# A change to a kernel

A Trainium2 kernel in Tile. Each change is traced through the code before it is run; then its result is given, and at the end why.

## The inputs

From the reference program:

~~~python
D_MODEL = 1024
BATCH = 1
SEQ = 256
DEPTH = 2
RET_HEADS = 4
RET_DK = 256
RET_DV = 512
RET_CHUNK = 128
MLA_HEADS = 8
MLA_NOPE = 128
MLA_ROPE = 64
MLA_V = 128
MLA_Q_RANK = 256
MLA_KV_RANK = 256
ATTN_Q_BLOCK = 128
MOBA_HEADS = 16
MOBA_DH = D_MODEL // MOBA_HEADS
MOBA_BLOCK = 256
MOBA_TOPK = 3
MOBA_Q_CHUNK = 32
ROPE_THETA = 10000.0
LN_EPS = 1e-5
RMS_EPS = 1e-6
NEG = -1e30
DN_ALPHA = (2.0 * DEPTH) ** 0.25
DN_BETA = (8.0 * DEPTH) ** -0.25
N_EVEN = (DEPTH + 1) // 2
N_ODD = DEPTH // 2
RET_W = RET_HEADS * RET_DV
MLA_W = MLA_HEADS * MLA_V
MOBA_W = MOBA_HEADS * MOBA_DH
EVEN_SPLITS = (RET_HEADS * RET_DK, RET_HEADS * RET_DK, RET_W, RET_W,
               MLA_Q_RANK, MLA_KV_RANK, MLA_ROPE, MLA_W)
EVEN_IN = sum(EVEN_SPLITS)
ODD_SPLITS = (MOBA_W, MOBA_W, MOBA_W, MOBA_W)
ODD_IN = sum(ODD_SPLITS)
DEPTH_2 = 1
CHUNK = 64
ATT_HEADS = 8
ATT_HEAD_DIM = 64
ATT_WIDTH = ATT_HEADS * ATT_HEAD_DIM
N_PREV_CHUNKS = 8
BAND_CHUNKS = N_PREV_CHUNKS + 1
SSD_CONV = 4
def setup_inputs(seed=0):
    out = dict(first_inputs(seed))
    for name, value in second_inputs(seed + 1).items():
        if name != "x":
            out[name + "_2"] = value
    return out
def setup_inputs(seed=0):
    import zlib
    import numpy as np
    out = dict(_drawn_inputs(seed))
    spreads = {}
    factors = {'q_norm_even': 8.0, 'kv_norm_even': 8.0, 'rel_bias_2': 8.0, 'conv_b_2': 6.454}
    for name, (base, spread) in spreads.items():
        noise = np.random.default_rng([zlib.crc32(name.encode()), seed]).standard_normal(out[name].shape)
        drawn = base * np.exp(spread * noise) if base else spread * noise
        out[name] = __import__('jax').numpy.asarray(drawn.astype(out[name].dtype))
    for name, factor in factors.items():
        out[name] = (out[name] * factor).astype(out[name].dtype)
    return out
~~~

## The kernel

This version passes the check below.

~~~python
import math
from contextlib import ExitStack
import concourse.bass as bass
import concourse.tile as tile
from concourse import mybir
from concourse._compat import with_exitstack
F32 = mybir.dt.float32
F32R = mybir.dt.float32r
I32 = mybir.dt.int32
AF = mybir.ActivationFunctionType
OP = mybir.AluOpType
AX = mybir.AxisListType
PSUM = bass.MemoryType.PSUM
P = 128
S = 256
D = 1024
ALPHA = float((2.0 * 2) ** 0.25)
NEG = -1e30
PI = 3.14159250259399414
TWO_PI_1 = 6.28125
TWO_PI_2 = 0.0019340515136718750
TWO_PI_3 = 2.0 * math.pi - TWO_PI_1 - TWO_PI_2
MAGIC = 12582912.0
C_DECAY = 0
C_CAUSAL = C_DECAY + 4 * 384
C_BAND = C_CAUSAL + 256
C_TRIL = C_BAND + 256
C_UPPER = C_TRIL + 384
C_TOTAL = C_UPPER + 128
E_IDENT = 0
E_INVR = 128
E_INVP = E_INVR + 1
E_ONES = E_INVP + 32
E_TOTAL = E_ONES + 1
@with_exitstack
def kernel_body(ctx: ExitStack, tc: tile.TileContext, a: dict, out: bass.AP):
    nc = tc.nc
    ec = ctx.enter_context
    raw_p = ec(tc.tile_pool(name="raw", bufs=4))
    hi_p = ec(tc.tile_pool(name="hi", bufs=6))
    lo_p = ec(tc.tile_pool(name="lo", bufs=6))
    const = ec(tc.tile_pool(name="const", bufs=1))
    row_p = ec(tc.tile_pool(name="row", bufs=3))
    s4_p = ec(tc.tile_pool(name="s4", bufs=22))
    tmp_p = ec(tc.tile_pool(name="tmp", bufs=8))
    sm_p = ec(tc.tile_pool(name="small", bufs=16))
    mm_p = ec(tc.tile_pool(name="mm", bufs=4, space=PSUM))
    at_p = ec(tc.tile_pool(name="at", bufs=4, space=PSUM))
    V, A, G, T, SY = nc.vector, nc.scalar, nc.gpsimd, nc.tensor, nc.sync
    def mm():
        return mm_p.tile([P, 512], F32, name="mm", tag="mm")
    def at():
        return at_p.tile([P, 512], F32, name="at", tag="at")
    def tmp(name="tmp"):
        return tmp_p.tile([P, 512], F32, name=name, tag="tmp")
    def small(n, name="small"):
        return sm_p.tile([P, n], F32, name=name, tag=f"small{n}", bufs=16 if n <= 6 else 2)
    def s4(name, dt=F32):
        return s4_p.tile([P, 1024], dt, name=name, tag="s4")
    def group(name):
        return tuple(s4(name + x, F32R).rearrange("p (b n) -> p b n", b=4) for x in "hl")
    def f(ap):
        return ap.bitcast(F32)
    cst = const.tile([P, C_TOTAL], F32, name="cst")
    early = const.tile([P, E_TOTAL], F32, name="early")
    ident = early[:, E_IDENT:E_IDENT + 128]
    used = {}
    def unit(name, kb, nb):
        i = used.get(name, 0)
        used[name] = i + 1
        n = kb * nb
        r = raw_p.tile([P, 1024], F32, name="raw", tag="raw")
        h = hi_p.tile([P, 1024], F32R, name="hi", tag="hi")
        l = lo_p.tile([P, 1024], F32R, name="lo", tag="lo")
        SY.dma_start(r[:, :n], a[name][i])
        A.copy(h[:, :n], r[:, :n])
        V.tensor_tensor(l[:, :n], r[:, :n], f(h[:, :n]), op=OP.subtract)
        return (h[:, :n].rearrange("p (k n) -> p k n", k=kb), l[:, :n].rearrange("p (k n) -> p k n", k=kb))
    def mm3(ps, lh, ll, rh, rl, start, stop):
        T.matmul(ps, lh, rh, start=start, stop=False)
        T.matmul(ps, lh, rl, start=False, stop=False)
        T.matmul(ps, ll, rh, start=False, stop=stop)
    def blk(gs, k, sl=slice(0, S)):
        h, l = gs[k // 4]
        return h[:, k % 4, sl], l[:, k % 4, sl]
    def natural(gs, name, n, kbs, chunks=1, us=None):
        K = sum(kbs)
        res = []
        if us is None:
            us = [[unit(name, k, n) for k in kbs] for _ in range(chunks)]
        for u in us:
            res.append([mm(), mm()])
        for t in (0, 1):
            for c in range(chunks):
                ps = res[c][t]
                k = 0
                for (wh, wl), nk in zip(us[c], kbs):
                    for j in range(nk):
                        ah, al = blk(gs, k, slice(t * P, (t + 1) * P))
                        mm3(ps[:, :n], ah, al, wh[:, j], wl[:, j], k == 0, k == K - 1)
                        k += 1
        return res
    def transposed(gs, cols, K):
        ps = mm()
        for b, (wh, wl) in enumerate(cols):
            o = ps[:, b * 256:(b + 1) * 256]
            for k in range(K):
                ah, al = blk(gs, k)
                mm3(o, wh[:, k], wl[:, k], ah, al, k == 0, k == K - 1)
        return ps
    def tblocks(gs, name):
        return transposed(gs, [unit(name, 8, 128) for _ in range(2)], 8)
    def split_T(src, g, t, nblk=4, rev=False):
        pt = at()
        for b in range(nblk):
            T.transpose(pt[:, b * P:(b + 1) * P], src[:, b * P:(b + 1) * P], ident)
        pv = pt[:, :nblk * P].rearrange("p (b n) -> p b n", b=nblk)
        if rev:
            pv = pv[:, :, ::-1]
        sl = slice(t * P, (t + 1) * P)
        A.copy(g[0][:, :nblk, sl], pv)
        V.tensor_tensor(g[1][:, :nblk, sl], pv, f(g[0][:, :nblk, sl]), op=OP.subtract)
    def rsq(dst, src):
        G.tensor_tensor(dst, src, mhalf[:, :1].to_broadcast(list(src.shape)), op=OP.pow)
    mhalf = const.tile([P, 1], F32, name="mhalf")
    G.memset(mhalf, -0.5)
    warm = const.tile([P, 1], F32, name="warm")
    A.activation(warm, mhalf, AF.Sin)
    xf = [s4("xTf") for _ in range(2)]
    xT = [group("x") for _ in range(2)]
    def load_x(i):
        o = slice(2 * (i % 2), 2 * (i % 2) + 2)
        r = xf[i // 2].rearrange("p (b n) -> p b n", b=4)[:, o]
        SY.dma_start(r, a["xT"][i].rearrange("p (b n) -> p b n", b=2))
        g = xT[i // 2]
        A.copy(g[0][:, o], r)
        V.tensor_tensor(g[1][:, o], r, f(g[0][:, o]), op=OP.subtract)
    first = []
    for i in range(4):
        load_x(i)
        first.append(unit("w_rv", 2, 512))
    posT_i = tmp_p.tile([P, 512], I32, name="posT_i", tag="tmp")[:, :S]
    posN_i = const.tile([P, 2], I32, name="posN_i")
    A.dma_start(posT_i, a["pos"].to_broadcast([P, S]))
    A.dma_start(posN_i, a["pos"].rearrange("o (t p) -> p (o t)", p=P))
    A.dma_start(early, a["early"])
    mla_g = const.tile([P, 2, 2], F32, name="mla_g")
    A.dma_start(mla_g, a["mla_g"])
    posT = tmp("posT")
    V.tensor_copy(posT[:, :S], posT_i)
    posN = small(2, "posN")
    V.tensor_copy(posN, posN_i)
    ang = tmp("ang")
    V.tensor_scalar(ang[:, :S], posT[:, :S], early[:, E_INVR:E_INVR + 1], None, op0=OP.mult)
    for t in range(2):
        V.tensor_scalar(ang[:, S + 32 * t:S + 32 * t + 32], early[:, E_INVP:E_INVP + 32], posN[:, t:t + 1], None,
                        op0=OP.mult)
    NA = S + 64
    trig = const.tile([P, 2, NA], F32, name="trig")
    for which in range(2):
        q = tmp("turns")
        V.tensor_scalar(q[:, :NA], ang[:, :NA], 1.0 / (2.0 * math.pi), 0.25 * which, op0=OP.mult, op1=OP.add)
        V.tensor_scalar(q[:, :NA], q[:, :NA], MAGIC, MAGIC, op0=OP.add, op1=OP.subtract)
        r = tmp("red")
        V.scalar_tensor_tensor(r[:, :NA], q[:, :NA], -TWO_PI_1, ang[:, :NA], op0=OP.mult, op1=OP.add)
        V.scalar_tensor_tensor(r[:, :NA], q[:, :NA], -TWO_PI_2, r[:, :NA], op0=OP.mult, op1=OP.add)
        V.scalar_tensor_tensor(r[:, :NA], q[:, :NA], -TWO_PI_3, r[:, :NA], op0=OP.mult, op1=OP.add)
        V.tensor_scalar(r[:, :NA], r[:, :NA], 0.5 * math.pi * which, PI, op0=OP.add, op1=OP.min)
        V.tensor_scalar(r[:, :NA], r[:, :NA], -PI, None, op0=OP.max)
        A.activation(trig[:, which], r[:, :NA], AF.Sin)
    sinT, cosT = trig[:, 0, :S], trig[:, 1, :S]
    def sinN(t):
        return trig[:, 0, S + 32 * t:S + 32 * t + 32]
    def cosN(t):
        return trig[:, 1, S + 32 * t:S + 32 * t + 32]
    def bc(ap, n):
        return ap.unsqueeze(1).to_broadcast([ap.shape[0], n, ap.shape[1]])
    def rope_nat(dst, ps, H, cos, sin):
        n = H * 64
        p4 = ps[:, :n].rearrange("p (h d) -> p h d", d=32)
        x = tmp("ropec")
        y = tmp("ropes")
        x4 = x[:, :n].rearrange("p (h d) -> p h d", d=32)
        y4 = y[:, :n].rearrange("p (h d) -> p h d", d=32)
        V.tensor_tensor(x4, p4, bc(cos, 2 * H), op=OP.mult)
        V.tensor_tensor(y4, p4, bc(sin, 2 * H), op=OP.mult)
        d4 = dst.rearrange("p (h c d) -> p h c d", c=2, d=32)
        xv = x[:, :n].rearrange("p (h c d) -> p h c d", c=2, d=32)
        yv = y[:, :n].rearrange("p (h c d) -> p h c d", c=2, d=32)
        V.tensor_tensor(d4[:, :, 0], xv[:, :, 0], yv[:, :, 1], op=OP.subtract)
        V.tensor_tensor(d4[:, :, 1], yv[:, :, 0], xv[:, :, 1], op=OP.add)
    def softmax_T(ps, bias, scale):
        sc = tmp("sc")
        mx = small(2, "mx")
        sm = small(2, "sm")
        for t, w in ((0, slice(0, 128)), (1, slice(128, 384))):
            V.tensor_tensor_reduce(out=sc[:, w], in0=ps[:, w], in1=bias(t), op0=OP.add, op1=OP.max, scale=1.0,
                                   scalar=NEG, accum_out=mx[:, t:t + 1])
        nm = small(2, "nm")
        V.tensor_scalar(nm, mx, -scale, None, op0=OP.mult)
        for t, w in ((0, slice(0, 128)), (1, slice(128, 384))):
            A.activation(sc[:, w], sc[:, w], AF.Exp, bias=nm[:, t:t + 1], scale=scale, accum_out=sm[:, t:t + 1])
        ri = small(2, "ri")
        V.reciprocal(ri, sm)
        pt = at()
        for b in range(3):
            T.transpose(pt[:, b * P:(b + 1) * P], sc[:, b * P:(b + 1) * P], ident)
        pT = tmp("pT")
        A.copy(pT[:, :384], pt[:, :384])
        return pT, ri
    def gate(gs, name, src):
        for t, ps in enumerate(natural(gs, name, 512, [2] * 4)[0]):
            z = tmp("silu")
            A.activation(z, ps, AF.Silu)
            V.tensor_tensor(src[t], src[t], z, op=OP.mult)
    def ret_v(h, us=None):
        v = s4("rv").rearrange("p (t n) -> p t n", t=2)
        for t, ps in enumerate(natural(xT, "w_rv", 512, [2] * 4, us=us)[0]):
            A.copy(v[:, t], ps)
        return v
    rv = {0: ret_v(0, [first])}
    cq = []
    ssq = const.tile([P, 4], F32, name="ssq")
    rs = const.tile([P, 4], F32, name="rs")
    for i in range(2):
        ps = tblocks(xT, "w_mqkv")
        c = tmp("c")
        sq = tmp("sq")
        p3 = ps.rearrange("p (b n) -> p b n", b=2)
        c3 = c.rearrange("p (b n) -> p b n", b=2)
        A.activation(sq, ps, AF.Square)
        for b in range(2):
            V.tensor_scalar(c3[:, b], p3[:, b], mla_g[:, i, b:b + 1], None, op0=OP.mult)
        chl = s4("chl", F32R).rearrange("p (x b n) -> p x b n", x=2, b=2)
        A.copy(chl[:, 0], c3)
        V.tensor_tensor(chl[:, 1], c3, f(chl[:, 0]), op=OP.subtract)
        cq.append([(chl[:, 0], chl[:, 1])])
        s3 = sq.rearrange("p (b n) -> p b n", b=2)
        pss = at()
        for t in range(2):
            for b in range(2):
                T.matmul(pss[:, t:t + 1], s3[:, b, t * P:(t + 1) * P], early[:, E_ONES:E_ONES + 1], start=b == 0,
                         stop=b == 1)
        V.tensor_scalar(ssq[:, 2 * i:2 * i + 2], pss[:, 0:2], 1.0 / 256, 1e-6, op0=OP.mult, op1=OP.add)
    rsq(rs, ssq)
    prb = at()
    for j in range(4):
        T.matmul(prb[:, j * P:(j + 1) * P], rs[:, j:j + 1].to_broadcast([P, P]), ident, start=True, stop=True)
    mis = s4("mis")
    rsB = mis[:, 0:512].rearrange("p (i n) -> p i n", i=2)
    kpeT = mis[:, 512:768]
    A.copy(rsB, prb.rearrange("p (i n) -> p i n", i=2))
    for t, ps in enumerate(natural(xT, "w_mkr", 64, [8])[0]):
        kp = tmp("kp")
        rope_nat(kp[:, 0:64], ps, 1, cosN(t), sinN(t))
        V.tensor_copy(kp[:, 64:128], kp[:, 0:64])
        pt = at()
        T.transpose(pt[:, :P], kp[:, :P], ident)
        V.tensor_copy(kpeT[:, t * P:(t + 1) * P], pt[:, :P])
    def ret_qk(h):
        r = s4("rqk").rearrange("p (i b n) -> p i b n", i=2, b=2)
        for i in range(2):
            ps = tblocks(xT, "w_rqk")
            p3 = ps.rearrange("p (b n) -> p b n", b=2)
            x = tmp("rc")
            y = tmp("rsn")
            x3 = x.rearrange("p (b n) -> p b n", b=2)
            y3 = y.rearrange("p (b n) -> p b n", b=2)
            V.tensor_tensor(x3, p3, bc(cosT, 2), op=OP.mult)
            V.tensor_tensor(y3, p3, bc(sinT, 2), op=OP.mult)
            V.tensor_tensor(r[:, i, 0], x3[:, 0], y3[:, 1], op=OP.subtract)
            V.tensor_tensor(r[:, i, 1], x3[:, 1], y3[:, 0], op=OP.add)
        return r
    catg = []
    def ret_att(h, r, v):
        ps = at()
        for j, (o, q0) in enumerate(((slice(0, 256), 0), (slice(256, 384), 128))):
            for b in range(2):
                T.matmul(ps[:, o], r[:, 1, b, j * P:(j + 1) * P], r[:, 0, b, q0:S], start=b == 0, stop=b == 1)
        sc = tmp("rsc")
        V.tensor_tensor(sc[:, :384], ps[:, :384], cst[:, C_DECAY + 384 * h:C_DECAY + 384 * (h + 1)], op=OP.mult)
        res = s4("ro").rearrange("p (t n) -> p t n", t=2)
        for t in range(2):
            po = at()
            if t == 0:
                T.matmul(po, sc[:, 0:128], v[:, 0], start=True, stop=True)
            else:
                T.matmul(po, sc[:, 128:256], v[:, 0], start=True, stop=False)
                T.matmul(po, sc[:, 256:384], v[:, 1], start=False, stop=True)
            st = small(6, "st")
            V.bn_stats(st, po)
            mv = small(2, "mv")
            V.bn_aggr(mv, st)
            rr = small(2, "rr")
            V.tensor_scalar(rr[:, 0:1], mv[:, 1:2], 1e-5, None, op0=OP.add)
            rsq(rr[:, 0:1], rr[:, 0:1])
            V.scalar_tensor_tensor(rr[:, 1:2], mv[:, 0:1], -1.0, rr[:, 0:1], op0=OP.mult, op1=OP.mult)
            A.activation(res[:, t], po, AF.Identity, bias=rr[:, 1:2], scale=rr[:, 0:1])
        return [res[:, 0], res[:, 1]]
    rqk = {0: ret_qk(0)}
    SY.dma_start(cst, a["cst"])
    qn, kn = [], []
    for i, (nm, dst) in enumerate((("w_uqn", qn), ("w_ukn", kn))):
        for c in range(2):
            d = s4("qkn").rearrange("p (h n) -> p h n", h=4)
            dst.append(d)
            wh, wl = unit(nm, 2, 512)
            for e in range(2):
                cols = [(wh[:, :, (2 * e + b) * P:(2 * e + b + 1) * P], wl[:, :, (2 * e + b) * P:(2 * e + b + 1) * P])
                        for b in range(2)]
                ps = transposed(cq[i], cols, 2)
                V.tensor_tensor(d[:, 2 * e:2 * e + 2], ps.rearrange("p (b n) -> p b n", b=2), bc(rsB[:, i], 2),
                                op=OP.mult)
    qpeT = s4("qpeT").rearrange("p (b n) -> p b n", b=4)
    for t, ps in enumerate(natural(cq[0], "w_uqp", 512, [2])[0]):
        tr = small(64, "tr")
        V.tensor_scalar(tr[:, 0:32], cosN(t), rs[:, t:t + 1], None, op0=OP.mult)
        V.tensor_scalar(tr[:, 32:64], sinN(t), rs[:, t:t + 1], None, op0=OP.mult)
        qp = tmp("qp")
        rope_nat(qp, ps, 8, tr[:, 0:32], tr[:, 32:64])
        pt = at()
        for b in range(4):
            T.transpose(pt[:, b * P:(b + 1) * P], qp[:, b * P:(b + 1) * P], ident)
        A.copy(qpeT[:, :, t * P:(t + 1) * P], pt.rearrange("p (b n) -> p b n", b=4))
    vm = [s4("vm") for _ in range(2)]
    for c in range(2):
        for t, ps in enumerate(natural(cq[1], "w_uv", 512, [2])[0]):
            A.activation(vm[t][:, c * 512:(c + 1) * 512], ps, AF.Copy, scale=rs[:, 2 + t:3 + t])
    def causal(t):
        return cst[:, C_CAUSAL + 128:C_CAUSAL + 256] if t == 0 else cst[:, C_CAUSAL:C_CAUSAL + 256]
    def mla_head(h):
        ps = at()
        pr = slice(64 * (h % 2), 64 * (h % 2) + 64)
        qh, kh = qn[h // 4][:, h % 4], kn[h // 4][:, h % 4]
        for t, o, ks in ((0, slice(0, 128), 128), (1, slice(128, 384), 256)):
            q = slice(t * P, (t + 1) * P)
            T.matmul(ps[:, o], qh[:, q], kh[:, :ks], start=True, stop=False)
            T.matmul(ps[:, o], qpeT[pr, h // 2, q], kpeT[pr, :ks], start=False, stop=True)
        pT, ri = softmax_T(ps, causal, float(192 ** -0.5))
        po = at()
        vs = slice(h * P, (h + 1) * P)
        T.matmul(po[:, 0:128], pT[:, 0:128], vm[0][:, vs], start=True, stop=True)
        T.matmul(po[:, 128:256], pT[:, 128:256], vm[0][:, vs], start=True, stop=False)
        T.matmul(po[:, 128:256], pT[:, 256:384], vm[1][:, vs], start=False, stop=True)
        for t in range(2):
            V.tensor_scalar(mo[t][:, vs], po[:, t * P:(t + 1) * P], ri[:, t:t + 1], None, op0=OP.mult)
    def nat_T(src):
        g = group("cat")
        for t in range(2):
            split_T(src[t], g, t)
        catg.append(g)
    def cols(x, c):
        return [y[:, c * 512:(c + 1) * 512] for y in x]
    rqk[1] = ret_qk(1)
    rv[1] = ret_v(1)
    mo = [s4("mo") for _ in range(2)]
    for h in range(8):
        mla_head(h)
    ro = {}
    for h in range(4):
        if h >= 2:
            rqk[h] = ret_qk(h)
            rv[h] = ret_v(h)
        ro[h] = ret_att(h, rqk.pop(h), rv.pop(h))
    for c in range(2):
        gate(xT, "w_mg", cols(mo, c))
        nat_T(cols(mo, c))
    for h in range(4):
        gate(xT, "w_rg", ro[h])
        nat_T(ro.pop(h))
    def row(src):
        r = row_p.tile([P, D], F32, name="row", tag="row")
        A.dma_start(r, src.to_broadcast([P, D]))
        return r
    def out_proj(gs, name, nk, skew=4):
        acc = [[mm(), mm()] for _ in range(2)]
        tail = []
        def go(u, k, t, cs=(0, 1)):
            wh, wl = u
            ah, al = blk(gs, k, slice(t * P, (t + 1) * P))
            for c in cs:
                w = slice(c * 512, (c + 1) * 512)
                mm3(acc[t][c], ah, al, wh[:, 0, w], wl[:, 0, w], k == 0, k == nk - 1)
        for k in range(nk):
            u = unit(name, 1, 1024)
            if k < nk - skew:
                go(u, k, 0)
                go(u, k, 1)
            else:
                tail.append((u, k))
        for t in range(2):
            for c in range(2):
                for u, k in tail:
                    go(u, k, t, (c,))
            yield t, acc[t]
    def norm_stats(x):
        st = small(12, "st2")
        for c in range(2):
            V.bn_stats(st[:, 6 * c:6 * c + 6], x[:, c * 512:(c + 1) * 512])
        mv = small(2, "mv2")
        V.bn_aggr(mv, st.rearrange("p (c s) -> p c s", c=2))
        rr = small(1, "rr2")
        V.tensor_scalar(rr, mv[:, 1:2], 1e-5, None, op0=OP.add)
        rsq(rr, rr)
        return mv, rr
    def rms_scale(x):
        ss = small(2, "ss")
        for c in range(2):
            j = tmp("junk")
            A.activation(j, x[:, c * 512:(c + 1) * 512], AF.Square, accum_out=ss[:, c:c + 1])
        rr = small(1, "rr2")
        V.tensor_tensor(rr, ss[:, 0:1], ss[:, 1:2], op=OP.add)
        V.tensor_scalar(rr, rr, 1.0 / D, 1e-5, op0=OP.mult, op1=OP.add)
        rsq(rr, rr)
        return rr
    def new_nat(nm):
        return [s4(nm) for _ in range(2)]
    def post_ln(gen, xres, g, b, dst, post):
        for t, acc in gen:
            d = dst[t]
            for c in range(2):
                w = slice(c * 512, (c + 1) * 512)
                V.scalar_tensor_tensor(d[:, w], xres[t][:, w], ALPHA, acc[c], op0=OP.mult, op1=OP.add)
            mv, rr = norm_stats(d)
            for c in range(2):
                w = slice(c * 512, (c + 1) * 512)
                V.scalar_tensor_tensor(d[:, w], d[:, w], mv[:, 0:1], g[:, w], op0=OP.subtract, op1=OP.mult)
                V.scalar_tensor_tensor(d[:, w], d[:, w], rr, b[:, w], op0=OP.mult, op1=OP.add)
            post(t)
    xn = new_nat("xn")
    for t in range(2):
        A.dma_start(xn[t], a["x"][t * P:(t + 1) * P, :])
    g0, b0 = row(a["ln_g"][0:1]), row(a["ln_b"][0:1])
    x1 = new_nat("x1")
    x1T = [group("x1T") for _ in range(2)]
    def post0(t):
        for c in range(2):
            split_T(x1[t][:, c * 512:(c + 1) * 512], x1T[c], t)
    post_ln(out_proj(catg, "w_oe", 24), xn, g0, b0, x1, post0)
    bqT, bkT = [], []
    bv = [s4("bv") for _ in range(2)]
    catg = []
    def moba_proj(c):
        for dst in (bqT, bkT):
            d = s4("bqk").rearrange("p (b n) -> p b n", b=4)
            dst.append(d)
            for t, ps in enumerate(natural(x1T, "w_bqk", 512, [2] * 4)[0]):
                rp = tmp("rp")
                rope_nat(rp, ps, 8, cosN(t), sinN(t))
                pt = at()
                for b in range(4):
                    T.transpose(pt[:, b * P:(b + 1) * P], rp[:, b * P:(b + 1) * P], ident)
                A.copy(d[:, :, t * P:(t + 1) * P], pt.rearrange("p (b n) -> p b n", b=4))
        for t, ps in enumerate(natural(x1T, "w_bv", 512, [2] * 4)[0]):
            A.copy(bv[t][:, c * 512:(c + 1) * 512], ps)
    def head64(h, qT, kT, v, bias, scale):
        pr = slice(64 * (h % 2), 64 * (h % 2) + 64)
        q, k = qT[h // 8][pr, h // 2 % 4], kT[h // 8][pr, h // 2 % 4]
        ps = at()
        T.matmul(ps[:, 0:128], q[:, 0:128], k[:, 0:128], start=True, stop=True)
        T.matmul(ps[:, 128:384], q[:, 128:256], k, start=True, stop=True)
        pT, ri = softmax_T(ps, bias, scale)
        vs = slice(h * 64, (h + 1) * 64)
        po = at()
        T.matmul(po[:, 0:64], pT[:, 0:128], v[0][:, vs], start=True, stop=True)
        T.matmul(po[:, 64:128], pT[:, 128:256], v[0][:, vs], start=True, stop=False)
        T.matmul(po[:, 64:128], pT[:, 256:384], v[1][:, vs], start=False, stop=True)
        return po, ri, vs
    def moba_att(g):
        for h in range(8 * g, 8 * g + 8):
            po, ri, vs = head64(h, bqT, bkT, bv, causal, 0.125)
            for t in range(2):
                V.tensor_scalar(bo[t][:, vs], po[:, t * 64:(t + 1) * 64], ri[:, t:t + 1], None, op0=OP.mult)
    bo = [s4("bo") for _ in range(2)]
    moba_proj(0)
    moba_att(0)
    moba_proj(1)
    moba_att(1)
    for c in range(2):
        gate(x1T, "w_bg", cols(bo, c))
        nat_T(cols(bo, c))
    g1, b1 = row(a["ln_g"][1:2]), row(a["ln_b"][1:2])
    x2 = new_nat("x2")
    x2T = [group("x2T") for _ in range(2)]
    wmix = row(a["norm_mix"])
    def post1(t):
        rr = rms_scale(x2[t])
        for c in range(2):
            w = slice(c * 512, (c + 1) * 512)
            hn = tmp("hn")
            V.scalar_tensor_tensor(hn, x2[t][:, w], rr, wmix[:, w], op0=OP.mult, op1=OP.mult)
            split_T(hn, x2T[c], t)
    post_ln(out_proj(catg, "w_oo", 8), x1, g1, b1, x2, post1)
    prm = const.tile([P, 12 * 4 + 12 + 8 + 8 + 16 + 16], F32, name="prm")
    convw = prm[:, 0:48].rearrange("p (c j) -> p c j", c=12)
    convb, dskip, ssdw = prm[:, 48:60], prm[:, 60:68], prm[:, 68:76]
    dtb, alog = prm[:, 76:92], prm[:, 92:108]
    G.dma_start(convw, a["conv_w"])
    G.dma_start(convb, a["conv_b"])
    G.dma_start(dskip, a["d_skip"])
    G.dma_start(ssdw, a["ssd_w"])
    G.dma_start(dtb, a["dt_bias"].to_broadcast([P, 16]))
    G.dma_start(alog, a["a_log"].to_broadcast([P, 16]))
    cv = [s4("cv")]
    cv = [cv[0][:, 0:512], cv[0][:, 512:1024]]
    for t, ps in enumerate(natural(x2T, "w_cv", 512, [2] * 4)[0]):
        A.copy(cv[t], ps)
    dtr = const.tile([P, 2, 16], F32, name="dtr")
    for t, ps in enumerate(natural(x2T, "w_dt", 16, [8])[0]):
        V.tensor_tensor(dtr[:, t], ps[:, :16], dtb, op=OP.add)
    xs = []
    for i in range(6):
        if i % 2 == 0:
            xs.append(s4("xs").rearrange("p (b n) -> p b n", b=4))
        ps = tblocks(x2T, "w_xbc")
        xp = tmp_p.tile([P, 2, S + 3], F32, name="xp", tag="xp", bufs=2)
        G.memset(xp[:, :, 0:3], 0.0)
        A.copy(xp[:, :, 3:], ps.rearrange("p (b n) -> p b n", b=2))
        yy = tmp("cy")
        for b in range(2):
            c = 2 * i + b
            y = yy[:, b * S:(b + 1) * S]
            V.tensor_scalar(y, xp[:, b, 0:S], convw[:, c, 0:1], convb[:, c:c + 1], op0=OP.mult, op1=OP.add)
            for j in range(1, 4):
                V.scalar_tensor_tensor(y, xp[:, b, j:j + S], convw[:, c, j:j + 1], y, op0=OP.mult, op1=OP.add)
        o = 2 * (i % 2)
        A.activation(xs[i // 2][:, o:o + 2], yy.rearrange("p (b n) -> p b n", b=2), AF.Silu)
    BT = [xs[2][:, 0], xs[2][:, 1]]
    CT = [xs[2][:, 2], xs[2][:, 3]]
    cqT = s4("cqT").rearrange("p (b n) -> p b n", b=4)
    ckT = s4("ckT").rearrange("p (b n) -> p b n", b=4)
    for nm, dst in (("w_cq", cqT), ("w_ck", ckT)):
        for i in range(2):
            ps = tblocks(x2T, nm)
            p3 = ps.rearrange("p (b n) -> p b n", b=2)
            if dst is ckT:
                A.copy(dst[:, 2 * i:2 * i + 2], p3)
            else:
                for t in range(2):
                    w = slice(t * P, (t + 1) * P)
                    A.activation(dst[:, 2 * i:2 * i + 2, w], p3[:, :, w][:, :, ::-1], AF.Copy, scale=0.125)
    def t32(nm):
        return sm_p.tile([P, 32], F32, name=nm, tag="t32", bufs=12)
    def fl(x):
        return x.rearrange("p t h -> p (t h)")
    d0 = fl(dtr)
    ab = t32("ab")
    V.scalar_tensor_tensor(ab, d0, -1.0, d0, op0=OP.mult, op1=OP.min)
    ex = t32("ex")
    A.activation(ex, ab, AF.Exp)
    den = t32("den")
    V.tensor_scalar(den, ex, 2.0, None, op0=OP.add)
    V.reciprocal(den, den)
    ss_ = t32("sden")
    V.tensor_tensor(ss_, ex, den, op=OP.mult)
    s2 = t32("s2")
    V.tensor_tensor(s2, ss_, ss_, op=OP.mult)
    pl = t32("pl")
    V.tensor_scalar(pl, s2, 2.0 / 15, 2.0 / 13, op0=OP.mult, op1=OP.add)
    for n in (11, 9, 7, 5, 3, 1):
        V.tensor_tensor(pl, pl, s2, op=OP.mult)
        V.tensor_scalar(pl, pl, 2.0 / n, None, op0=OP.add)
    V.tensor_tensor(pl, pl, ss_, op=OP.mult)
    dt = t32("dt")
    V.scalar_tensor_tensor(dt, d0, 0.0, pl, op0=OP.max, op1=OP.add)
    eA = small(16, "eA")
    A.activation(eA, alog, AF.Exp)
    aa = t32("aa")
    for t in range(2):
        V.scalar_tensor_tensor(aa[:, 16 * t:16 * t + 16], dt[:, 16 * t:16 * t + 16], -1.0, eA, op0=OP.mult,
                               op1=OP.mult)
    upper = cst[:, C_UPPER:C_UPPER + 128]
    pcs = at()
    for t in range(2):
        T.matmul(pcs[:, 16 * t:16 * t + 16], upper, aa[:, 16 * t:16 * t + 16], start=True, stop=True)
    acs = t32("acs")
    V.tensor_copy(acs, pcs[:, 0:32])
    T.matmul(pcs[:, 32:48], early[:, E_ONES:E_ONES + 1].to_broadcast([P, P]), aa[:, 0:16], start=True, stop=True)
    acx = small(16, "acx")
    V.tensor_tensor(acx, acs[:, 0:16], pcs[:, 32:48], op=OP.subtract)
    cbT = []
    for g in range(2):
        ps = at()
        T.matmul(ps[:, 0:256], BT[g][:, 0:128], CT[g], start=True, stop=True)
        T.matmul(ps[:, 256:384], BT[g][:, 128:256], CT[g][:, 128:256], start=True, stop=True)
        cb = const.tile([P, 384], F32, name=f"cb{g}")
        V.tensor_tensor(cb, ps[:, :384], cst[:, C_TRIL:C_TRIL + 384], op=OP.mult)
        cbT.append(cb)
    Xn = [s4("Xn") for _ in range(2)]
    for t in range(2):
        for g in range(2):
            pt = at()
            for b in range(4):
                T.transpose(pt[:, b * P:(b + 1) * P], xs[g][:, b, t * P:(t + 1) * P], ident)
            V.tensor_tensor(Xn[t][:, g * 512:(g + 1) * 512].rearrange("p (h d) -> p h d", d=64),
                            pt.rearrange("p (h d) -> p h d", d=64),
                            dt[:, 16 * t + 8 * g:16 * t + 8 * g + 8].unsqueeze(2).to_broadcast([P, 8, 64]),
                            op=OP.mult)
    sz = []
    for i in range(4):
        if i % 2 == 0:
            sz.append(s4("sz").rearrange("p (b n) -> p b n", b=4))
        ps = tblocks(x2T, "w_z")
        o = 2 * (i % 2)
        A.activation(sz[i // 2][:, o:o + 2], ps.rearrange("p (b n) -> p b n", b=2), AF.Silu)
    catg = []
    grs = const.tile([P, 4], F32, name="grs")
    for g in range(2):
        yT = s4("yT").rearrange("p (b n) -> p b n", b=4)
        for b in range(4):
            pa = at()
            py = at()
            for e in range(2):
                h = 8 * g + 2 * b + e
                o = e * 256
                for t in range(2):
                    T.matmul(pa[:, o + t * P:o + (t + 1) * P],
                             aa[:, 16 * t + h:16 * t + h + 1].to_broadcast([P, P]), upper, start=True, stop=True)
                m = tmp("m")
                V.tensor_scalar(m[:, 0:128], pa[:, o:o + 128], acs[:, h:h + 1], 0.0, op0=OP.subtract, op1=OP.min)
                V.tensor_scalar(m[:, 128:256], pa[:, o + 128:o + 256], acx[:, h:h + 1], 0.0, op0=OP.subtract,
                                op1=OP.min)
                V.tensor_scalar(m[:, 256:384], pa[:, o + 128:o + 256], acs[:, 16 + h:17 + h], 0.0, op0=OP.subtract,
                                op1=OP.min)
                A.activation(m[:, :384], m[:, :384], AF.Exp)
                V.tensor_tensor(m[:, :384], m[:, :384], cbT[g], op=OP.mult)
                hs = slice(h * 64, (h + 1) * 64)
                oy = py[64 * e:64 * e + 64]
                T.matmul(oy[:, 0:128], Xn[0][:, hs], m[:, 0:128], start=True, stop=True)
                T.matmul(oy[:, 128:256], Xn[0][:, hs], m[:, 128:256], start=True, stop=False)
                T.matmul(oy[:, 128:256], Xn[1][:, hs], m[:, 256:384], start=False, stop=True)
            V.scalar_tensor_tensor(yT[:, b], xs[g][:, b], dskip[:, 4 * g + b:4 * g + b + 1], py[:, 0:256],
                                   op0=OP.mult, op1=OP.add)
            V.tensor_tensor(yT[:, b], yT[:, b], sz[g][:, b], op=OP.mult)
        pss = at()
        for b in range(4):
            sq = tmp("sq")
            A.activation(sq[:, :S], yT[:, b], AF.Square)
            for t in range(2):
                T.matmul(pss[:, 2 * b + t:2 * b + t + 1], sq[:, t * P:(t + 1) * P], early[:, E_ONES:E_ONES + 1],
                         start=True, stop=True)
        sg_ = small(2, "sgn")
        V.tensor_reduce(sg_, pss[:, 0:8].rearrange("p (b t) -> p t b", t=2), op=OP.add, axis=AX.X)
        V.tensor_scalar(sg_, sg_, 1.0 / 512, 1e-5, op0=OP.mult, op1=OP.add)
        rsq(grs[:, 2 * g:2 * g + 2], sg_)
        prb = at()
        for t in range(2):
            T.matmul(prb[:, t * P:(t + 1) * P], grs[:, 2 * g + t:2 * g + t + 1].to_broadcast([P, P]), ident,
                     start=True, stop=True)
        for b in range(4):
            V.scalar_tensor_tensor(yT[:, b], yT[:, b], ssdw[:, 4 * g + b:4 * g + b + 1], prb[:, 0:256],
                                   op0=OP.mult, op1=OP.mult)
        cg = group("cat")
        A.copy(cg[0], yT)
        V.tensor_tensor(cg[1], yT, f(cg[0]), op=OP.subtract)
        catg.append(cg)
    bias = [s4("bias") for _ in range(2)]
    bias = [b.rearrange("p (h n) -> p h n", h=4) for b in bias]
    rb = a["rel_bias"]
    for i in range(2):
        G.dma_start(bias[i], bass.AP(tensor=rb.tensor, offset=rb.offset + 1 + 513 * 4 * i,
                                     ap=[[1, P], [513, 4], [1, 256]]))
        for h in range(4):
            G.tensor_tensor(bias[i][:, h], bias[i][:, h], cst[:, C_BAND:C_BAND + 256], op=OP.add)
    ao = s4("ao").rearrange("p (t n) -> p t n", t=2)
    for h in range(8):
        def bandb(t, h=h):
            return bias[h // 4][:, h % 4, 128:256] if t == 0 else bias[h // 4][:, h % 4, 0:256]
        po, ri, vs = head64(h, [cqT], [ckT], cv, bandb, 1.0)
        for t in range(2):
            A.activation(ao[:, t, vs], po[:, t * 64:(t + 1) * 64], AF.Copy, scale=ri[:, t:t + 1])
    cg = group("cat")
    for t in range(2):
        split_T(ao[:, t], cg, t, rev=True)
    catg.append(cg)
    wmlp = row(a["norm_mlp"])
    h1 = new_nat("h1")
    h1T = [group("h1T") for _ in range(2)]
    rmlp = const.tile([P, 2], F32, name="rmlp")
    for t, acc in out_proj(catg, "w_o2", 12):
        for c in range(2):
            w = slice(c * 512, (c + 1) * 512)
            V.tensor_tensor(h1[t][:, w], acc[c], x2[t][:, w], op=OP.add)
            hn = tmp("hn")
            V.tensor_tensor(hn, h1[t][:, w], wmlp[:, w], op=OP.mult)
            split_T(hn, h1T[c], t)
        rr = rms_scale(h1[t])
        V.tensor_tensor(rmlp[:, t:t + 1], rr, rr, op=OP.mult)
    ffg = []
    for i in range(16):
        ps = tblocks(h1T, "w_f1")
        r = tmp("relu")
        A.activation(r, ps, AF.Relu)
        u = tmp("relu2")
        V.scalar_tensor_tensor(u, ps, 0.0, r, op0=OP.max, op1=OP.mult)
        if i % 2 == 0:
            ffg.append(group("ff"))
        hT, lT = ffg[-1]
        o = slice(2 * (i % 2), 2 * (i % 2) + 2)
        u3 = u.rearrange("p (b n) -> p b n", b=2)
        A.copy(hT[:, o], u3)
        V.tensor_tensor(lT[:, o], u3, f(hT[:, o]), op=OP.subtract)
    wfin = row(a["norm_final"])
    for t, acc in out_proj(ffg, "w_f2", 32):
        for c in range(2):
            w = slice(c * 512, (c + 1) * 512)
            V.scalar_tensor_tensor(h1[t][:, w], acc[c], rmlp[:, t:t + 1], h1[t][:, w], op0=OP.mult, op1=OP.add)
        rr = rms_scale(h1[t])
        for c in range(2):
            w = slice(c * 512, (c + 1) * 512)
            V.scalar_tensor_tensor(h1[t][:, w], h1[t][:, w], rr, wfin[:, w], op0=OP.mult, op1=OP.mult)
            SY.dma_start(out[t * P:(t + 1) * P, w], h1[t][:, w])
def _units(np, M, kbs, col_sets):
    res = []
    for cols in col_sets:
        k = 0
        for kb in kbs:
            blk = M[k * 128:(k + kb) * 128][:, cols]
            nb = blk.shape[1]
            res.append(blk.reshape(kb, 128, nb).transpose(1, 0, 2).reshape(128, kb * nb))
            k += kb
    return np.ascontiguousarray(np.stack(res))
def _consts(np):
    c = np.zeros((128, C_TOTAL), np.float32)
    i = np.arange(128)
    for h in range(4):
        lg = math.log(1.0 - 2.0 ** (-5.0 - h))
        o = C_DECAY + 384 * h
        rel = (np.arange(256)[None, :] - i[:, None]).astype(np.float64)
        d = np.where(rel >= 0, np.exp(lg * np.maximum(rel, 0.0)), 0.0) / 16.0
        c[:, o:o + 256] = d
        c[:, o + 256:o + 384] = d[:, :128]
    causal = np.where(i[None, :] <= i[:, None], 0.0, NEG)
    c[:, C_CAUSAL + 128:C_CAUSAL + 256] = causal
    c[:, C_BAND + 128:C_BAND + 256] = np.where(i[None, :] // 64 <= (127 - i[:, None]) // 64, 0.0, NEG)
    tri = (i[:, None] <= i[None, :]).astype(np.float32)
    c[:, C_TRIL:C_TRIL + 128] = tri
    c[:, C_TRIL + 128:C_TRIL + 256] = 1.0
    c[:, C_TRIL + 256:C_TRIL + 384] = tri
    c[:, C_UPPER:C_UPPER + 128] = tri
    lin = np.linspace(0.0, 1.0, 128, dtype=np.float32)
    e = np.zeros((128, E_TOTAL), np.float32)
    e[:, E_IDENT:E_IDENT + 128] = np.eye(128)
    e[:, E_INVR] = np.float32(1.0) / np.power(np.float32(10000.0), lin)
    ex = np.arange(0, 64, 2, dtype=np.float32) / np.float32(64)
    e[:, E_INVP:E_INVP + 32] = np.float32(1.0) / np.power(np.float32(10000.0), ex)
    e[:, E_ONES] = 1.0
    return c, e
def _arrays(np, inp):
    ar = np.arange
    g = {}
    x = inp["x"][0]
    g["x"] = x
    g["xT"] = np.ascontiguousarray(x.T.reshape(4, 2, 128, 256).transpose(0, 2, 1, 3).reshape(4, 128, 512))
    g["pos"] = inp["positions"]
    g["cst"], g["early"] = _consts(np)
    W = inp["w_in_even"][0]
    n512 = lambda lo, n: [ar(lo + 512 * c, lo + 512 * (c + 1)) for c in range(n)]
    n128 = lambda lo, n: [ar(lo + 128 * c, lo + 128 * (c + 1)) for c in range(n)]
    qk = []
    for h in range(4):
        for base in (0, 1024):
            o = base + 256 * h
            qk += [o + ar(0, 256, 2), o + ar(1, 256, 2)]
    g["w_rqk"] = _units(np, W, [8], qk)
    g["w_rv"] = _units(np, W, [2] * 4, n512(2048, 4))
    g["w_rg"] = _units(np, W, [2] * 4, n512(4096, 4))
    g["w_mqkv"] = _units(np, W, [8], n128(6144, 4))
    g["w_mkr"] = _units(np, W, [8], [ar(6656, 6720)])
    g["w_mg"] = _units(np, W, [2] * 4, n512(6720, 2))
    g["mla_g"] = np.ascontiguousarray(
        np.stack([inp["q_norm_even"][0], inp["kv_norm_even"][0]]).reshape(2, 2, 128).transpose(2, 0, 1))
    U = inp["w_uq_even"][0]
    hd = ar(8)[:, None] * 192
    nc_ = (hd + ar(128)[None, :]).reshape(-1)
    g["w_uqn"] = _units(np, U, [2], [nc_[:512], nc_[512:]])
    g["w_uqp"] = _units(np, U, [2], [(hd + 128 + ar(64)[None, :]).reshape(-1)])
    U = inp["w_ukv_even"][0]
    hd = ar(8)[:, None] * 256
    nc_ = (hd + ar(128)[None, :]).reshape(-1)
    g["w_ukn"] = _units(np, U, [2], [nc_[:512], nc_[512:]])
    vc = (hd + 128 + ar(128)[None, :]).reshape(-1)
    g["w_uv"] = _units(np, U, [2], [vc[:512], vc[512:]])
    full = [ar(1024)]
    W = inp["w_out_even"][0]
    order = np.concatenate([ar(2048, 3072), ar(2048)])
    g["w_oe"] = _units(np, W[order], [1] * 24, full)
    W = inp["w_in_odd"][0]
    g["w_bg"] = _units(np, W, [2] * 4, n512(3072, 2))
    g["w_bqk"] = _units(np, W, [2] * 4, [ar(0, 512), ar(1024, 1536), ar(512, 1024), ar(1536, 2048)])
    g["w_bv"] = _units(np, W, [2] * 4, n512(2048, 2))
    g["w_oo"] = _units(np, inp["w_out_odd"][0], [1] * 8, full)
    g["ln_g"] = inp["ln_g"]
    g["ln_b"] = inp["ln_b"]
    W = inp["w_in_2"][0]
    g["w_cq"] = _units(np, W, [8], n128(0, 4))
    g["w_ck"] = _units(np, W, [8], n128(512, 4))
    g["w_cv"] = _units(np, W, [2] * 4, n512(1024, 1))
    g["w_z"] = _units(np, W, [8], n128(1536, 8))
    g["w_xbc"] = _units(np, W, [8], n128(2560, 12))
    g["w_dt"] = _units(np, W, [8], [ar(4096, 4112)])
    g["conv_w"] = np.ascontiguousarray(inp["conv_w_2"][0].reshape(4, 12, 128).transpose(2, 1, 0))
    g["conv_b"] = np.ascontiguousarray(inp["conv_b_2"][0].reshape(12, 128).T)
    g["d_skip"] = np.ascontiguousarray(np.repeat(inp["d_skip_2"][0], 64).reshape(8, 128).T)
    g["ssd_w"] = np.ascontiguousarray(inp["ssd_norm_w_2"][0].reshape(8, 128).T)
    g["dt_bias"] = inp["dt_bias_2"]
    g["a_log"] = inp["a_log_2"]
    g["rel_bias"] = np.ascontiguousarray(inp["rel_bias_2"][0][::-1].T)
    order = np.concatenate([ar(512, 1536), ar(512)])
    g["w_o2"] = _units(np, inp["w_out_2"][0][order], [1] * 12, full)
    g["w_f1"] = _units(np, inp["w_ff1_2"][0], [8], n128(0, 32))
    g["w_f2"] = _units(np, inp["w_ff2_2"][0], [1] * 32, full)
    g["norm_mix"] = inp["norm_mix_w_2"]
    g["norm_mlp"] = inp["norm_mlp_w_2"]
    g["norm_final"] = inp["norm_final_w_2"].reshape(1, 1024)
    return g
def kernel(**inputs):
    import numpy as _np
    import concourse.bacc as _bacc
    from concourse.bass_utils import run_bass_kernel_spmd as _run
    nc = _bacc.Bacc("TRN2", target_bir_lowering=False, num_devices=1)
    host = _arrays(_np, {k: _np.asarray(v) for k, v in inputs.items()})
    arrays, aps = {}, {}
    for name, arr in host.items():
        arr = _np.ascontiguousarray(arr)
        arrays[f"in_{name}"] = arr
        aps[name] = nc.dram_tensor(f"in_{name}", arr.shape, mybir.dt.from_np(arr.dtype), kind="ExternalInput").ap()
    out = nc.dram_tensor("out_0", (S, D), F32, kind="ExternalOutput").ap()
    with tile.TileContext(nc) as tc:
        kernel_body(tc, aps, out)
    r = _run(nc, [arrays], core_ids=[0])
    return r.results[0]["out_0"].reshape(1, S, D)
~~~

## The check

Each version is built for the chip and then run in the instruction-level simulator with its race detector on. The run must end, and the outputs must be finite and agree with the reference within bounds. A version can fail by a data race, a semaphore race, a deadlock, NaN or inf, wrong values, a read of memory that it has not written, or a refusal by the build. The simulator fills memory that was never written with NaN and refuses most reads of bytes that still belong to an earlier tile. Tile gives a tile its slot at its first write; tiles of one tag take their slots in the order in which the code first writes them, while other ready work may be reordered; a deadlock over slots is found when the kernel is built. The race detector takes semaphore waits and drains, with what follows from them, as order. Queue order serves between TensorE's matmuls and transposes, except in the row-tile case below; on another engine it does not order a compute instruction's write after an earlier compute instruction's read, whatever the distance. It also counts as data races, when nothing orders them, two engines on one PSUM bank and 32-partition quadrant, reads included; two matmuls from different row tiles of one tiling mode into one bank and quadrant; and two Pool instructions in which different Q7 cores both read or both write the same 16 partitions, the cores being counted from each operand's start partition. A wait on an engine's compute instruction covers its earlier compute instructions. Most reads of SBUF or PSUM bytes last written under another tensor's name are refused, padding included.

## Change 1, to the kernel above

~~~diff
--- before.py
+++ after.py
@@ -36,25 +36,28 @@
 def kernel_body(ctx: ExitStack, tc: tile.TileContext, a: dict, out: bass.AP):
     nc = tc.nc
     ec = ctx.enter_context
-    raw_p = ec(tc.tile_pool(name="raw", bufs=4))
+    raw_p = ec(tc.tile_pool(name="raw", bufs=3))
     hi_p = ec(tc.tile_pool(name="hi", bufs=6))
     lo_p = ec(tc.tile_pool(name="lo", bufs=6))
     const = ec(tc.tile_pool(name="const", bufs=1))
-    row_p = ec(tc.tile_pool(name="row", bufs=3))
-    s4_p = ec(tc.tile_pool(name="s4", bufs=22))
-    tmp_p = ec(tc.tile_pool(name="tmp", bufs=8))
+    row_p = ec(tc.tile_pool(name="row", bufs=2))
+    s4_p = ec(tc.tile_pool(name="s4", bufs=21))
+    tmp_p = ec(tc.tile_pool(name="tmp", bufs=4))
     sm_p = ec(tc.tile_pool(name="small", bufs=16))
     mm_p = ec(tc.tile_pool(name="mm", bufs=4, space=PSUM))
     at_p = ec(tc.tile_pool(name="at", bufs=4, space=PSUM))
     V, A, G, T, SY = nc.vector, nc.scalar, nc.gpsimd, nc.tensor, nc.sync
     def mm():
         return mm_p.tile([P, 512], F32, name="mm", tag="mm")
-    def at():
-        return at_p.tile([P, 512], F32, name="at", tag="at")
+    def at(kind):
+        return at_p.tile([P, 512], F32, name=kind, tag=kind, bufs={"ps": 2, "pt": 1, "po": 1}[kind])
+    tbufs = {"sc": 3, "pT": 2, "m": 2, "cy": 2}
     def tmp(name="tmp"):
+        if name in tbufs:
+            return tmp_p.tile([P, 512], F32, name=name, tag=name, bufs=tbufs[name])
         return tmp_p.tile([P, 512], F32, name=name, tag="tmp")
     def small(n, name="small"):
-        return sm_p.tile([P, n], F32, name=name, tag=f"small{n}", bufs=16 if n <= 6 else 2)
+        return sm_p.tile([P, n], F32, name=name, tag=name, bufs=4 if n <= 16 else 2)
     def s4(name, dt=F32):
         return s4_p.tile([P, 1024], dt, name=name, tag="s4")
     def group(name):
@@ -111,7 +114,7 @@
     def tblocks(gs, name):
         return transposed(gs, [unit(name, 8, 128) for _ in range(2)], 8)
     def split_T(src, g, t, nblk=4, rev=False):
-        pt = at()
+        pt = at("pt")
         for b in range(nblk):
             T.transpose(pt[:, b * P:(b + 1) * P], src[:, b * P:(b + 1) * P], ident)
         pv = pt[:, :nblk * P].rearrange("p (b n) -> p b n", b=nblk)
@@ -202,7 +205,7 @@
             A.activation(sc[:, w], sc[:, w], AF.Exp, bias=nm[:, t:t + 1], scale=scale, accum_out=sm[:, t:t + 1])
         ri = small(2, "ri")
         V.reciprocal(ri, sm)
-        pt = at()
+        pt = at("pt")
         for b in range(3):
             T.transpose(pt[:, b * P:(b + 1) * P], sc[:, b * P:(b + 1) * P], ident)
         pT = tmp("pT")
@@ -236,14 +239,14 @@
         V.tensor_tensor(chl[:, 1], c3, f(chl[:, 0]), op=OP.subtract)
         cq.append([(chl[:, 0], chl[:, 1])])
         s3 = sq.rearrange("p (b n) -> p b n", b=2)
-        pss = at()
+        pss = at("po")
         for t in range(2):
             for b in range(2):
                 T.matmul(pss[:, t:t + 1], s3[:, b, t * P:(t + 1) * P], early[:, E_ONES:E_ONES + 1], start=b == 0,
                          stop=b == 1)
         V.tensor_scalar(ssq[:, 2 * i:2 * i + 2], pss[:, 0:2], 1.0 / 256, 1e-6, op0=OP.mult, op1=OP.add)
     rsq(rs, ssq)
-    prb = at()
+    prb = at("po")
     for j in range(4):
         T.matmul(prb[:, j * P:(j + 1) * P], rs[:, j:j + 1].to_broadcast([P, P]), ident, start=True, stop=True)
     mis = s4("mis")
@@ -254,7 +257,7 @@
         kp = tmp("kp")
         rope_nat(kp[:, 0:64], ps, 1, cosN(t), sinN(t))
         V.tensor_copy(kp[:, 64:128], kp[:, 0:64])
-        pt = at()
+        pt = at("pt")
         T.transpose(pt[:, :P], kp[:, :P], ident)
         V.tensor_copy(kpeT[:, t * P:(t + 1) * P], pt[:, :P])
     def ret_qk(h):
@@ -273,7 +276,7 @@
         return r
     catg = []
     def ret_att(h, r, v):
-        ps = at()
+        ps = at("ps")
         for j, (o, q0) in enumerate(((slice(0, 256), 0), (slice(256, 384), 128))):
             for b in range(2):
                 T.matmul(ps[:, o], r[:, 1, b, j * P:(j + 1) * P], r[:, 0, b, q0:S], start=b == 0, stop=b == 1)
@@ -281,7 +284,7 @@
         V.tensor_tensor(sc[:, :384], ps[:, :384], cst[:, C_DECAY + 384 * h:C_DECAY + 384 * (h + 1)], op=OP.mult)
         res = s4("ro").rearrange("p (t n) -> p t n", t=2)
         for t in range(2):
-            po = at()
+            po = at("po")
             if t == 0:
                 T.matmul(po, sc[:, 0:128], v[:, 0], start=True, stop=True)
             else:
@@ -318,7 +321,7 @@
         V.tensor_scalar(tr[:, 32:64], sinN(t), rs[:, t:t + 1], None, op0=OP.mult)
         qp = tmp("qp")
         rope_nat(qp, ps, 8, tr[:, 0:32], tr[:, 32:64])
-        pt = at()
+        pt = at("pt")
         for b in range(4):
             T.transpose(pt[:, b * P:(b + 1) * P], qp[:, b * P:(b + 1) * P], ident)
         A.copy(qpeT[:, :, t * P:(t + 1) * P], pt.rearrange("p (b n) -> p b n", b=4))
@@ -329,7 +332,7 @@
     def causal(t):
         return cst[:, C_CAUSAL + 128:C_CAUSAL + 256] if t == 0 else cst[:, C_CAUSAL:C_CAUSAL + 256]
     def mla_head(h):
-        ps = at()
+        ps = at("ps")
         pr = slice(64 * (h % 2), 64 * (h % 2) + 64)
         qh, kh = qn[h // 4][:, h % 4], kn[h // 4][:, h % 4]
         for t, o, ks in ((0, slice(0, 128), 128), (1, slice(128, 384), 256)):
@@ -337,7 +340,7 @@
             T.matmul(ps[:, o], qh[:, q], kh[:, :ks], start=True, stop=False)
             T.matmul(ps[:, o], qpeT[pr, h // 2, q], kpeT[pr, :ks], start=False, stop=True)
         pT, ri = softmax_T(ps, causal, float(192 ** -0.5))
-        po = at()
+        po = at("po")
         vs = slice(h * P, (h + 1) * P)
         T.matmul(po[:, 0:128], pT[:, 0:128], vm[0][:, vs], start=True, stop=True)
         T.matmul(po[:, 128:256], pT[:, 128:256], vm[0][:, vs], start=True, stop=False)
@@ -447,7 +450,7 @@
             for t, ps in enumerate(natural(x1T, "w_bqk", 512, [2] * 4)[0]):
                 rp = tmp("rp")
                 rope_nat(rp, ps, 8, cosN(t), sinN(t))
-                pt = at()
+                pt = at("pt")
                 for b in range(4):
                     T.transpose(pt[:, b * P:(b + 1) * P], rp[:, b * P:(b + 1) * P], ident)
                 A.copy(d[:, :, t * P:(t + 1) * P], pt.rearrange("p (b n) -> p b n", b=4))
@@ -456,12 +459,12 @@
     def head64(h, qT, kT, v, bias, scale):
         pr = slice(64 * (h % 2), 64 * (h % 2) + 64)
         q, k = qT[h // 8][pr, h // 2 % 4], kT[h // 8][pr, h // 2 % 4]
-        ps = at()
+        ps = at("ps")
         T.matmul(ps[:, 0:128], q[:, 0:128], k[:, 0:128], start=True, stop=True)
         T.matmul(ps[:, 128:384], q[:, 128:256], k, start=True, stop=True)
         pT, ri = softmax_T(ps, bias, scale)
         vs = slice(h * 64, (h + 1) * 64)
-        po = at()
+        po = at("po")
         T.matmul(po[:, 0:64], pT[:, 0:128], v[0][:, vs], start=True, stop=True)
         T.matmul(po[:, 64:128], pT[:, 128:256], v[0][:, vs], start=True, stop=False)
         T.matmul(po[:, 64:128], pT[:, 256:384], v[1][:, vs], start=False, stop=True)
@@ -570,7 +573,7 @@
         V.scalar_tensor_tensor(aa[:, 16 * t:16 * t + 16], dt[:, 16 * t:16 * t + 16], -1.0, eA, op0=OP.mult,
                                op1=OP.mult)
     upper = cst[:, C_UPPER:C_UPPER + 128]
-    pcs = at()
+    pcs = at("ps")
     for t in range(2):
         T.matmul(pcs[:, 16 * t:16 * t + 16], upper, aa[:, 16 * t:16 * t + 16], start=True, stop=True)
     acs = t32("acs")
@@ -580,7 +583,7 @@
     V.tensor_tensor(acx, acs[:, 0:16], pcs[:, 32:48], op=OP.subtract)
     cbT = []
     for g in range(2):
-        ps = at()
+        ps = at("ps")
         T.matmul(ps[:, 0:256], BT[g][:, 0:128], CT[g], start=True, stop=True)
         T.matmul(ps[:, 256:384], BT[g][:, 128:256], CT[g][:, 128:256], start=True, stop=True)
         cb = const.tile([P, 384], F32, name=f"cb{g}")
@@ -589,7 +592,7 @@
     Xn = [s4("Xn") for _ in range(2)]
     for t in range(2):
         for g in range(2):
-            pt = at()
+            pt = at("pt")
             for b in range(4):
                 T.transpose(pt[:, b * P:(b + 1) * P], xs[g][:, b, t * P:(t + 1) * P], ident)
             V.tensor_tensor(Xn[t][:, g * 512:(g + 1) * 512].rearrange("p (h d) -> p h d", d=64),
@@ -608,8 +611,8 @@
     for g in range(2):
         yT = s4("yT").rearrange("p (b n) -> p b n", b=4)
         for b in range(4):
-            pa = at()
-            py = at()
+            pa = at("ps")
+            py = at("po")
             for e in range(2):
                 h = 8 * g + 2 * b + e
                 o = e * 256
@@ -632,7 +635,7 @@
             V.scalar_tensor_tensor(yT[:, b], xs[g][:, b], dskip[:, 4 * g + b:4 * g + b + 1], py[:, 0:256],
                                    op0=OP.mult, op1=OP.add)
             V.tensor_tensor(yT[:, b], yT[:, b], sz[g][:, b], op=OP.mult)
-        pss = at()
+        pss = at("po")
         for b in range(4):
             sq = tmp("sq")
             A.activation(sq[:, :S], yT[:, b], AF.Square)
@@ -643,7 +646,7 @@
         V.tensor_reduce(sg_, pss[:, 0:8].rearrange("p (b t) -> p t b", t=2), op=OP.add, axis=AX.X)
         V.tensor_scalar(sg_, sg_, 1.0 / 512, 1e-5, op0=OP.mult, op1=OP.add)
         rsq(grs[:, 2 * g:2 * g + 2], sg_)
-        prb = at()
+        prb = at("po")
         for t in range(2):
             T.matmul(prb[:, t * P:(t + 1) * P], grs[:, 2 * g + t:2 * g + t + 1].to_broadcast([P, P]), ident,
                      start=True, stop=True)
~~~

### Trace

1. The diff, in order:
   - `raw` 4→3, `row` 3→2, `s4` 22→21, `tmp` 8→4 buffers.
   - `at(kind)` splits the four PSUM slots into tags ps (2), pt (1) and po (1).
   - `tmp` gives sc (3), pT (2), m (2) and cy (2) their own tags.
   - `small` is tagged by name, with 4 buffers for n ≤ 16, else 2.
   - `split_T`, `softmax_T`, the rope transposes and the `Xn` transposes take pt.
   - The attention scores, `pcs`, the cb scores and `pa` take ps.
   - `pss`, `prb`, the attention outputs and `py` take po.

2. Space. Per partition, raw gives back 4 KiB, row 4 KiB and s4 4 KiB. The tmp tiles go from 8 to 4+3+2+2+2 = 13 slots of 2 KiB, +10 KiB. The small tags grow by roughly 0.5 KiB. The net is a decrease of about 1.5 KiB. PSUM holds mm 4 + ps 2 + pt 1 + po 1 = 8 banks, the chip's full count in the Trainium skill's PSUM page. Nothing overflows.

3. `raw` at 3: each raw tile is written by DMA and read by the `A.copy` and the subtract in the same `unit`. `out_proj` keeps hi/lo units in `tail`, at most 4 of 6, but never raw. Three slots circulate.

4. PSUM tags. In `head64`, ps is read before pt is written, and pt is copied to `pT` before po. With pt=1 and po=1, head h+1 waits only for the copy or scaling of head h. In the SSD loop, `pa` takes one ps slot and `py` the po slot. `py` is read by the `yT` line before the next b. `pss` follows all the `py` tiles, and `prb` follows `pss` once `sg_` is reduced. `pcs` lives through `acx` while the cb `ps` can use the second slot. No cycle arises in any of these.

5. `tmp` at 4. The trig section holds `ang`, `turns` and `red`, three live; `posT_i` and `posT` end before. `rope_nat` holds ropec, ropes and kp/qp/rp, three. The MLA norm holds c and sq. The FFN holds relu and relu2. In the softmax, sc and pT have their own tags. Each count is at most 4.

6. `small` tags: mx, sm, nm, ri, st, mv and rr have 4 each and two or fewer are needed at a time. `tr` has 2 and one is live per t. `rr2` is shared by `norm_stats` and `rms_scale`, four slots, each consumed locally. `posN` is written once. This closes.

7. `s4` at 21. After the retention part, at most: six cat groups 12, xn 2, x1 2, x1T 4 = 20. In SSD, at g=1: x2 2, x2T 4, cv 1, xs[1] 1, cqT/ckT 2, Xn 2, sz[1] 1, cat 2, yT 1, cat 2 = 18 once xs[0] and sz[0] end. In the FFN: h1 2, h1T 4, eight ff groups 16 = 22, one above 21. Does the last `lT` block for ever? It is first written at i=14. h1T is last read by the i=15 matmuls, which write an mm tile and do not need `lT`. They and their weight units may be reordered ahead, then h1T frees four slots. That suspicion closes.

8. `row` at 2. Rows are first written by `A.dma_start(r, ...)` in order g0, b0, g1, b1, wmix, wmlp, wfin. g0 and b0 fill both slots and end with `post_ln` of layer 0. g1 and b1 then take the two slots. wmix, the fifth, needs g1 or b1 released.

9. When do g1 and b1 end? `post_ln(out_proj(catg, "w_oo", 8), x1, g1, b1, x2, post1)` runs t=0, then `post1(0)`, then t=1. At t=1 the lines with `g[:, w]` and `b[:, w]` write d = `x2[1]`. So both rows live until `x2[1]` is normalised. `post1(0)`, earlier in the code, reads `wmix[:, w]` into `hn` and calls `split_T(hn, x2T[c], t)`.

10. Could the t=1 work be scheduled ahead of the stalled `post1(0)`? Its accumulators are two of the four mm slots allotted in `out_proj`, and those matmuls need no wmix. But `x2[1]` is an s4 tile whose first write is the t=1 `V.scalar_tensor_tensor(d[:, w], xres..., acc[c])`. The s4 tag's first writes run in code order: x2[0] at t=0, then x2T[0] h and l, x2T[1] h and l in `post1(0)`, then x2[1]. So `x2[1]` cannot be given its slot before the four x2T tiles are written.

11. The chain closes on itself. The wmix DMA waits for g1 or b1. These wait for the t=1 normalisation of x2[1]. x2[1] waits for the first writes of x2T. Those wait for the transposes of `hn`, and `hn` waits for wmix. Free s4 slots do not help, since the order of first writes binds. With three row slots, g1 took the unused one, b1 followed g0 and wmix followed b0, all released by layer 0; the cycle exists only with two.

12. Other rows: g0/b0 are two only; wmlp reuses a slot after layer 1, and wfin follows. These would be fine on their own.

13. Weighing: the remaining suspicions close, and the row cycle holds on every schedule that keeps the order of first writes. It is a cycle over slots that the build should report before any simulation. The forecast is a deadlock around `wmix`, `g1`/`b1` and `x2`/`x2T`.

Verdict before the run: it deadlocks (chance of passing: 4 in 100).

### Result

The version deadlocked.

~~~text
DeadlockException: Deadlock detected!
Tile xp_4667 (needed by I-4668, InstMemset from kernel.py::520) is waiting for a slot of tag 'xp' (without tag= or offset=, a tile's tag is its name) of pool 'tmp' (bufs=2); all of that tag's slots are held by xp_4518, xp_4592.
Tile row_4081 (needed by I-4082, InstDMACopy from kernel.py::376) is waiting for a slot of tag 'row' (without tag= or offset=, a tile's tag is its name) of pool 'row' (bufs=2); all of that tag's slots are held by row_4071, row_4073.
Tile hi_4464 (needed by I-4467, InstTensorCopy from kernel.py::79) is waiting for a slot of tag 'hi' (without tag= or offset=, a tile's tag is its name) of pool 'hi' (bufs=6); all of that tag's slots are held by hi_4322, hi_4328, hi_4334, hi_4340, hi_4399, hi_4458.
Tile raw_4606 (needed by I-4609, InstDMACopy from kernel.py::78) is waiting for a slot of tag 'raw' (without tag= or offset=, a tile's tag is its name) of pool 'raw' (bufs=3); all of that tag's slots are held by raw_4463, raw_4531, raw_4537.
If the tiles on a line above must be live at the same time, raise bufs= for their tag or give some of them another tag.
  line 832, in kernel: with tile.TileContext(nc) as tc:
~~~

## Trying a fix

Steps 9 to 11 found this fault. `row_4081`, written by I-4082, is `wmix`; `row_4071` and `row_4073` are `g1` and `b1`, holding both slots. The `xp`, `hi` and `raw` lines are later work stalled behind the missing `x2T`. Both normalisations must precede `post1`.

~~~diff
--- before.py
+++ after.py
@@ -430,4 +430,5 @@
                 V.scalar_tensor_tensor(d[:, w], d[:, w], mv[:, 0:1], g[:, w], op0=OP.subtract, op1=OP.mult)
                 V.scalar_tensor_tensor(d[:, w], d[:, w], rr, b[:, w], op0=OP.mult, op1=OP.add)
+        for t in range(2):
             post(t)
     xn = new_nat("xn")
~~~

With `post` after the loop, `x2[0]` and `x2[1]` take their slots before any `x2T` tile, so `g1` and `b1` end without `wmix` and free its slot. No tile is added and `row` stays at 2. Layer 0 also defers `post0`, where the s4 count is still at most 20 of 21. The remaining risk is a second slot cycle, chiefly the last `lT` of the 22 tiles in the FFN, which needs the i=15 matmuls to run ahead. Chance of passing: 87 in 100.

The patched version passed the check.

The run confirms that the patched order breaks the slot cycle; the patched version was not run on a chip. The patch cures the fault and keeps `row` at 2. It gives up the chance for x2T or x1T to get slots before the t=1 tile, in layer 0 too, where none was needed. "Both normalisations must precede `post1`" is too strong: `bufs=3` on `row_p`, as in the first kernel, would be another place to mend.

## Why change 1 failed

The rule that decides the case comes from the check: tiles of one tag are first written in the order in which the code writes them. In the failing version that order held `x2[1]` behind work which needed `wmix`, even where s4 had free slots. Before the change the same `post1` was protected by the third row slot, so that `wmix` waited only for a row tile of layer 0.

On a chip. The build stops while the instructions are being ordered, so no program exists and nothing reaches a chip.

The trace in hindsight. The forecast was right. Steps 8 to 11 decided it, and they hold; the part played by `x2[1]` is derived from the order rule, since no line of the message names it, and the run of the patched version, which moves the first write of `x2[1]` ahead of `post1` and adds no slot, bears it out. One count is false, in step 7: the 18 for the SSD part includes the four x2T tiles, whose last readers are the `w_z` projections before the g loop, so they have ended by the second cat group and its list comes to 14. The error is on the safe side and does not touch the forecast. The recount gives 13 tmp slots, 8 PSUM banks, at most 20 s4 tiles after the retention part, and 22 in the FFN against 21. The patched version keeps the s4, tmp, raw, small, row and PSUM settings, so the doubts of steps 3 to 7 and step 12 are settled as harmless. Step 2's space doubt is settled by its own count: this version needs about 1.5 KiB per partition less than the first kernel, which passed.

To carry over. When the slots of a tag are cut, list its tiles in first-write order across a loop that calls a post step between trips: a tile first needed in that step must not wait for tiles that a later trip still reads, where that trip in its turn waits for the step. Include the first-write order of other tags in the chain, even where they have free slots.
